# A change to a kernel

A Trainium2 kernel in raw Bass. Each change is traced through the code before it is run; then its result is given, and at the end why.

## The inputs

From the reference program:

~~~python
D_MODEL = 4096
BATCH = 1
SEQ = 512
DEPTH = 1
N_MEM = 256
D_MIX = D_MODEL
HEAD_DIM = 128
ATT_WIDTH = D_MIX // 2
ATT_HEADS = ATT_WIDTH // HEAD_DIM
ATT_KV_HEADS = 4
KV_WIDTH = ATT_KV_HEADS * HEAD_DIM
WINDOW = 128
BLOCK = 128
ROPE_THETA = 500000.0
ROT_DIM = HEAD_DIM // 4
LRU_WIDTH = D_MIX // 4
LRU_BLOCKS = 8
LRU_BLOCK_DIM = LRU_WIDTH // LRU_BLOCKS
CONV_WIDTH = 4
CONV_PAD = (2, 1)
LRU_C = 8.0
MEM_HEADS = 4
MEM_WIDTH = D_MIX // 4
MEM_HEAD_DIM = MEM_WIDTH // MEM_HEADS
EPS = 1e-6
SPLIT_WIDTHS = [ATT_WIDTH, KV_WIDTH, KV_WIDTH, LRU_WIDTH, MEM_WIDTH, ATT_WIDTH, LRU_WIDTH, MEM_WIDTH]
IN_WIDTH = sum(SPLIT_WIDTHS)
kernel_name = "hymba_bidir_swa_rglru_memxattn"
_drawn_inputs = setup_inputs
def setup_inputs(seed: int = 0) -> dict:
    key = jax.random.key(seed)
    ks = jax.random.split(key, 20)
    f32 = jnp.float32
    nrm = lambda k, shape, scale: jax.random.normal(k, shape, f32) * scale
    gain = lambda k, shape: 1.0 + 0.1 * jax.random.normal(k, shape, f32)
    u = jax.random.uniform(ks[11], (DEPTH, 2, LRU_WIDTH), f32, 0.9, 0.999)
    a0 = jnp.power(u, 1.0 / LRU_C)
    lam = jnp.log(a0) - jnp.log1p(-a0)
    return {
        "x": nrm(ks[0], (BATCH, SEQ, D_MODEL), 1.0),
        "mem": nrm(ks[1], (BATCH, N_MEM, D_MODEL), 1.0),
        "pre_norm_gain": gain(ks[2], (DEPTH, D_MODEL)),
        "w_in": nrm(ks[3], (DEPTH, D_MODEL, IN_WIDTH), D_MODEL ** -0.5),
        "att_sink": nrm(ks[4], (DEPTH, ATT_HEADS), 0.5),
        "conv_w": nrm(ks[5], (DEPTH, CONV_WIDTH, LRU_WIDTH), CONV_WIDTH ** -0.5),
        "conv_b": nrm(ks[6], (DEPTH, LRU_WIDTH), 0.02),
        "lru_w_a": nrm(ks[7], (DEPTH, 2, LRU_BLOCKS, LRU_BLOCK_DIM, LRU_BLOCK_DIM), LRU_BLOCK_DIM ** -0.5),
        "lru_b_a": nrm(ks[8], (DEPTH, 2, LRU_WIDTH), 0.02),
        "lru_w_x": nrm(ks[9], (DEPTH, 2, LRU_BLOCKS, LRU_BLOCK_DIM, LRU_BLOCK_DIM), LRU_BLOCK_DIM ** -0.5),
        "lru_b_x": nrm(ks[10], (DEPTH, 2, LRU_WIDTH), 0.02),
        "lru_lambda": lam,
        "mem_norm_gain": gain(ks[12], (DEPTH, D_MODEL)),
        "w_mem_kv": nrm(ks[13], (DEPTH, D_MODEL, 2 * MEM_WIDTH), D_MODEL ** -0.5),
        "att_out_gain": gain(ks[14], (DEPTH, ATT_WIDTH)),
        "lru_out_gain": gain(ks[15], (DEPTH, LRU_WIDTH)),
        "mem_out_gain": gain(ks[16], (DEPTH, MEM_WIDTH)),
        "w_out": nrm(ks[17], (DEPTH, D_MIX, D_MODEL), D_MIX ** -0.5),
        "post_norm_gain": gain(ks[18], (DEPTH, D_MODEL)),
    }
def setup_inputs(seed=0):
    import zlib
    import numpy as np
    out = dict(_drawn_inputs(seed))
    spreads = {}
    factors = {'att_sink': 8.0, 'lru_b_a': 38.373, 'lru_b_x': 23.35}
    for name, (base, spread) in spreads.items():
        noise = np.random.default_rng([zlib.crc32(name.encode()), seed]).standard_normal(out[name].shape)
        drawn = base * np.exp(spread * noise) if base else spread * noise
        out[name] = __import__('jax').numpy.asarray(drawn.astype(out[name].dtype))
    for name, factor in factors.items():
        out[name] = (out[name] * factor).astype(out[name].dtype)
    return out
~~~

## The kernel

This version passes the check below. Parts that the changes do not touch are left out, as marked.

~~~python
from contextlib import ExitStack, contextmanager
import numpy as np
import concourse.bass as bass
from concourse import mybir
F32 = mybir.dt.float32
F32R = mybir.dt.float32r
ALU = mybir.AluOpType
ACT = mybir.ActivationFunctionType
AX = mybir.AxisListType
P = 128
D_MODEL = 4096
SEQ = 512
N_MEM = 256
EPS = 1e-6
KT = D_MODEL // P
NT = 4
BW = NT * P
SB = SEQ // P
MB = N_MEM // P
# ... lines 20 to 24 left out
MEM_SCALE = float(MEM_D) ** -0.5
LRU_TILES = 8
LRU_C = 8.0
ROT = 32
MASKED = -1.0e30
FIRST = 1
B_XLRU, B_K, B_V, B_Q, B_QMEM, B_Z, B_OUT, B_END = 4, 6, 7, 8, 12, 14, 22, 30
# ... lines 32 to 35 left out
RING = 4
LEAD = 3
HEAD_AT = (1, 8, 15, 22)
TILE_AT = (0, 16)
MEMHEAD_AT = (1, 8, 15, 22)
# ... lines 41 to 47 stand in the diff
          g_att, g_lru, g_mem, w_out, post_g, rope_cos, rope_sin, band_mask, identity, out):
    ctx = ExitStack()
    with ctx:
        def sem(name):
            return ctx.enter_context(nc.semaphore(name))
        used = {}
        def at(offset, name, shape, dt=F32):
            used[name] = offset + 32 * ((int(np.prod(shape[1:])) + 7) // 8)
            return nc.alloc_sbuf_tensor_at(name, shape, dt, offset=offset)
# ... lines 57 to 64 left out
        HI = 32 * ((nc.sbuf_base + 31) // 32)
        LO = HI + KT * SEQ * 4
# ... lines 67 to 71 left out
        y_hi = at(HI, "y_hi", [P, KT, SEQ], F32R)
        y_lo = at(LO, "y_lo", [P, SB, D_MODEL], F32R)
        mem_rows = at(LO + 2 * D_MODEL * 4, "mem_rows", [P, MB, D_MODEL])
        x_fin = at(HI, "x_fin", [P, SB, D_MODEL])
        o_fin = at(LO, "o_fin", [P, SB, D_MODEL])
        top = nc.sbuf_usable_end
        W = Region(LO + KT * SEQ * 4, top)
        w_raw = W("w_raw", [P, RAW, BW])
        w_hi = W("w_hi", [P, RING, BW], F32R)
        w_lo = W("w_lo", [P, RING, BW], F32R)
# ... lines 82 to 88 stand in the diff
        cdec = W("cdec", [P, 2 * LRU_TILES])
        tiny = W("tiny", [P, 48])
        stage = W("stage", [P, NT, SEQ])
        sq_acc = W("sq_acc", [P, SEQ])
        sq_tmp = W("sq_tmp", [P, SEQ])
        at_side = W.now
        R = Region(at_side, top)
        par_rows = R("par_rows", [P, 2, P])
# ... lines 97 to 103 left out
        R.now = at_side + 20480
        m_rms = R("m_rms", [P, N_MEM])
        w_more = R("w_more", [P, MEM_RAW - RAW, BW])
        R = Region(at_side, top)
        r_bc = R("r_bc", [P, 3, SEQ])
        at_late = R.now
# ... lines 110 to 113 left out
        R = Region(at_mixer, top)
# ... lines 115 to 124 left out
        R = Region(at_mixer, top)
# ... lines 126 to 142 left out
        R = Region(at_late, top)
# ... lines 144 to 153 left out
        mp = R("mp", [P, SB, N_MEM])
        mpt_hi = R("mpt_hi", [P, MB, SEQ], F32R)
        mpt_lo = R("mpt_lo", [P, MB, SEQ], F32R)
        R = Region(at_late, top)
# ... lines 158 to 165 stand in the diff
            return nc.dram_tensor(name, shape, dt, kind="Internal").ap()
        kvT = scratch("kvT", [4 * BW, N_MEM])
        projT = scratch("projT", [10 * BW, SEQ])
        yT = scratch("yT", [D_MODEL, SEQ])
        gT_hi = scratch("gT_hi", [D_MODEL, SEQ])
        gT_lo = scratch("gT_lo", [D_MODEL, SEQ])
        o_rows = scratch("o_rows", [SEQ, D_MODEL])
        raw_in = [sem(f"raw_in{s}") for s in range(MEM_RAW)]
        hi_ready, lo_ready, unit_done = sem("hi_ready"), sem("lo_ready"), sem("unit_done")
        tile_done, act_evac, dve_evac = sem("tile_done"), sem("act_evac"), sem("dve_evac")
        sig_done, z_held = sem("sig_done"), sem("z_held")
        proj_stored, y_stored, g_stored = sem("proj_stored"), sem("y_stored"), sem("g_stored")
        ident_in, const_in, gain_in, par_in = (sem(n) for n in ("ident_in", "const_in", "gain_in", "par_in"))
        par_tr, par_ready = sem("par_tr"), sem("par_ready")
# ... lines 180 to 186 left out
        x_scl, x_trd, x_ev, u_split = (sem(n) for n in ("x_scl", "x_trd", "x_ev", "u_split"))
        swapped, rope_mul, rope_done = sem("swapped"), sem("rope_mul"), sem("rope_done")
        q_in, k_in, v_in = sem("q_in"), sem("k_in"), sem("v_in")
        q_hid, q_lod, k_hid, k_lod = (sem(n) for n in ("q_hid", "q_lod", "k_hid", "k_lod"))
        v_trd, v_hid, v_lod = sem("v_trd"), sem("v_hid"), sem("v_lod")
        scored, row_max, max_neg, sink_diff = (sem(n) for n in ("scored", "row_max", "max_neg", "sink_diff"))
        sink_set = sem("sink_set")
        exped, sink_exp, denom, recip, normed = (sem(n) for n in ("exped", "sink_exp", "denom", "recip", "normed"))
        p_trd, pt_hid, pt_lod, pv_done = (sem(n) for n in ("p_trd", "pt_hid", "pt_lod", "pv_done"))
        y_out, y_sq, y_acc, y_free = sem("y_out"), sem("y_sq"), sem("y_acc"), sem("y_free")
        l_zero, l_xin, l_win, conv = (sem(n) for n in ("l_zero", "l_xin", "l_win", "conv"))
        l_mm, l_sig, l_exp, l_asq, l_ix = (sem(n) for n in ("l_mm", "l_sig", "l_exp", "l_asq", "l_ix"))
        l_neg, l_mult, l_b, l_scan, l_sum = (sem(n) for n in ("l_neg", "l_mult", "l_b", "l_scan", "l_sum"))
# ... lines 200 to 202 left out
        m_scored, m_max, m_neg, m_exp, m_rec, m_norm = (
            sem(n) for n in ("m_scored", "m_max", "m_neg", "m_exp", "m_rec", "m_norm"))
        mp_trd, mp_hid, mp_lod, m_pv = (sem(n) for n in ("mp_trd", "mp_hid", "mp_lod", "m_pv"))
        r_sum, r_sqrt, r_ready = sem("r_sum"), sem("r_sqrt"), sem("r_ready")
# ... lines 207 to 214 stand in the diff
        block = ctx.enter_context(nc.Block())
        def f32(ap):
            return ap.bitcast(F32)
        def u_lo_tile(k):
# ... lines 219 to 224 stand in the diff
            if mem or (isinstance(B, int) and B < B_MEM_END):
                i = k % MEM_RAW
                return (w_raw[:, i, :] if i < RAW else w_more[:, i - RAW, :]), raw_in[i], \
                    16 * (KT // MEM_RAW * B + k // MEM_RAW + 1)
            before = B_MEM_END * KT // MEM_RAW
            return w_raw[:, k % RAW, :], raw_in[k % RAW], \
                16 * (KT // RAW * B + (before - B_MEM_END * KT // RAW + k // RAW + 1))
        def start_counts(eng, *sems):
            for s in sems:
                eng.sem_inc(s, FIRST)
        GATED = B_OUT - B_Z
        @block.sync
        def _(sp):
            half = D_MODEL // 2
            rows = lambda v: v.rearrange("a (t p) -> (a t) p", p=P)
            def mem_load(c):
                sp.dma_start(mem_rows[:, :, c * 512:(c + 1) * 512],
                             mem[0, :, c * 512:(c + 1) * 512].rearrange("(b p) n -> p b n", p=P)).then_inc(mem_in[c % 4], 16)
# ... lines 243 to 249 stand in the diff
                cols = slice(h * half, (h + 1) * half)
                sp.dma_start(x_rows[:, b, cols], x[0, b * P:(b + 1) * P, cols]).then_inc(xrow_in[b], 16)
            def weights(B, k, src, mem=False):
                place, loaded, _ = raw_slot(B, k, mem)
                if mem or (isinstance(B, int) and 32 * B + k < 32 * B_MEM_END + RAW):
                    if not (isinstance(B, int) and 32 * B + k < MEM_RAW):
                        sp.wait_ge(lo_ready, 32 * B + k - MEM_RAW + 1)
                else:
                    sp.wait_ge(lo_ready, 32 * B + k - RAW + 1)
                sp.dma_start(place, src).then_inc(loaded, 16)
            def w_block(B, mat, col, at_unit=None, mem=False):
                for k in range(KT):
                    if at_unit and mem:
                        at_unit(k)
                    weights(B, k, mat[0, k * P:(k + 1) * P, bass.ds(col * BW, BW)], mem)
                    if at_unit and not mem:
                        at_unit(k)
# ... lines 267 to 301 left out
                def go(k):
                    for i, s in enumerate(TILE_AT):
                        if k == s:
                            t = (B - B_LRU) * 2 + i
                            sp.wait_ge(l_zero, 2)
                            sp.wait_ge(proj_stored, 64 * B - 64)
                            sp.wait_ge(conv, FIRST + 4 * t)
                            sp.dma_start(l_in[:, 2:2 + SEQ], projT[bass.ds(t * P, P), :]).then_inc(l_xin, 16)
                            sp.wait_ge(l_mm, FIRST + 4 * t)
                            for which, w in enumerate((w_a, w_x)):
                                sp.dma_start(l_w[:, which, :, :],
                                             w[0, :, bass.ds(t, 1), :, :].rearrange("d t c e -> c (d t) e"))\
                                  .then_inc(l_win, 16)
# ... lines 315 to 320 left out
                def go(k):
                    g = B - B_ATT
                    if k == 0:
                        sp.wait_ge(proj_stored, 64 * B_Q)
                        sp.wait_ge(conv, FIRST + 4 * LRU_TILES)
                        sp.wait_ge(l_mm, FIRST + 4 * LRU_TILES)
                        sp.wait_ge(l_ix, FIRST + 2 * LRU_TILES)
                        sp.wait_ge(scored, FIRST + 16 * g)
                        sp.dma_start(k_raw[:, :], projT[bass.ds(g * P + 2 * BW, P), :]).then_inc(k_in, 16)
                    for i, s in enumerate(HEAD_AT):
                        if k == (1 if i == 0 else HEAD_AT[i - 1] + 9):
                            if i == 0:
                                sp.wait_ge(proj_stored, 64 * B - 64)
                            sp.wait_ge(scored, FIRST + 16 * g + 4 * i)
                            sp.dma_start(q_raw[:, :], projT[bass.ds(g * BW + (4 * BW + i * P), P), :])\
                              .then_inc(q_in, 16)
                    if k == 3:
                        sp.wait_ge(pv_done, FIRST + 4 * g)
                        sp.dma_start(v_raw[:, :], projT[bass.ds(g * P + 3 * BW, P), :]).then_inc(v_in, 16)
# ... lines 340 to 362 left out
            w_block(B_MEMATT, w_in, 10, mem_loads)
            def gate_loads(B):
                def go(k):
                    n = k - 9
                    if 0 <= n < NT:
                        if n == 0:
                            sp.wait_ge(y_stored, 16 * 32)
                        sp.wait_ge(g_mul, FIRST + 4 * (B - 15) + n)
                        if not (isinstance(B, int) and B == 15):
                            sp.wait_ge(g_norm, FIRST + 4 * (B - 15))
# ... lines 373 to 404 stand in the diff
                    sp.dma_start(out[0, c * P:(c + 1) * P, h * half:(h + 1) * half],
                                 o_fin[:, c, h * half:(h + 1) * half]).then_inc(stored, 16)
# ... lines 407 to 413 stand in the diff
                for n in range(NT):
                    if k == 0:
                        bank_free(n)
                    cols = slice(n * P, (n + 1) * P)
                    acc = G[n][:, 0:width]
                    pe.matmul(acc, w_hi[:, slot, cols], hi[:, k, :], start=(k == 0), stop=False)
                    pe.matmul(acc, w_hi[:, slot, cols], lo(k), start=False, stop=False)
                    mm = pe.matmul(acc, w_lo[:, slot, cols], hi[:, k, :], start=False, stop=(k == KT - 1))
                    if n == NT - 1:
                        mm.then_inc(unit_done, 1)
                    elif k == KT - 1:
                        mm.then_inc(tile_done, 1)
            def after_copy(B, gated=0):
                done = 2 * (B - gated) - 2
                def wait(n):
                    pe.wait_ge(dve_evac if n % 2 else act_evac, done + n // 2 + 1)
                return wait
            def after_gate(B):
                def wait(n):
                    pe.wait_ge(z_held, 4 * (B - 1 - B_Z) + n + 1)
                return wait
            def gemm(B, hi, lo, width=SEQ, bank_free=None, at_unit=None):
                for k in range(KT):
                    if at_unit:
# ... lines 438 to 445 stand in the diff
                if t % 4 == 0:
                    pe.wait_ge(mem_in[t // 4 % 4], 16 * (t // 16 + 1))
                if t >= 4:
                    pe.wait_ge(m_lod, t - 3)
                elif t == 2:
                    pe.wait_ge(par_ready, 1)
                for b in range(MB):
                    tr = pe.transpose(X[t % 4][:, b * P:(b + 1) * P], mem_rows[:, b, t * P:(t + 1) * P],
                                      ident[:, :])
                tr.then_inc(m_trd, 1)
# ... lines 456 to 458 left out
            def spread_rms(k):
                if k == 1:
# ... lines 461 to 463 left out
                    for b in range(MB):
                        mm = pe.matmul(X[0][:, b * P:(b + 1) * P], ones[:, :], m_diag[:, b, :], start=True, stop=True)
# ... lines 466 to 575 left out
            def mem_attention(k):
# ... lines 577 to 584 left out
                for h, s in enumerate(MEMHEAD_AT):
# ... lines 586 to 613 left out
                    if k == s + 7:
                        pe.wait_ge(m_norm, SB * h + SB)
                        pe.wait_ge(mv_lod, h + 1)
                        for b in range(MB):
                            for i in range(SB):
                                tr = pe.transpose(X[2 + b][:, i * P:(i + 1) * P], mp[:, i, b * P:(b + 1) * P],
                                                  ident[:, :])
                            tr.then_inc(mp_trd, 1)
            def mem_values(h):
                pe.wait_ge(mp_lod, 2 * h + 2)
                pe.wait_ge(m_exp, SB * h + SB)
                for t in range(2):
                    for b in range(MB):
# ... lines 627 to 629 left out
                        mm = pe.matmul(X[t][:, :], mv_lo[:, v], mpt_hi[:, b, :], start=False, stop=(b == MB - 1))
                    mm.then_inc(m_pv, 1)
            gemm(B_MEMATT, u_hi, u_lo_tile, at_unit=mem_attention)
            def mem_norm(k):
                if k == 2:
                    pe.wait_ge(y_acc, FIRST + 32)
                    pe.wait_ge(y_sq, FIRST + 32)
                    out_norm(2, r_bc[:, 2, :], 2)
            gemm(B_Z + 1, u_hi, u_lo_tile, bank_free=after_gate(B_Z + 1), at_unit=mem_norm)
            with pe.Fori(B_Z + 2, B_OUT) as B:
                gemm(B, u_hi, u_lo_tile, bank_free=after_gate(B))
# ... lines 641 to 672 stand in the diff
                if not (isinstance(B, int) and 32 * B + k < RING):
                    act.wait_ge(unit_done, 32 * B + k - RING + 1)
                act.copy(w_hi[:, k % RING, :], raw).then_inc(hi_ready, 1)
            def u_part(k):
                act.wait_ge(x_ev, FIRST + k + 1)
                act.copy(u_hi[:, k, :].rearrange("p (b n) -> p b n", b=SB), x_rows[:, :, k * P:(k + 1) * P])\
                   .then_inc(u_split, 1)
            def evac(B, width=SEQ):
                for n in (0, 2):
                    act.wait_ge(tile_done, 3 * B + n + 1)
                    act.copy(stage[:, n, 0:width], G[n][:, 0:width]).then_inc(act_evac, 1)
            def body(B, side=None, before=None, evacuate=evac):
                for j in range(LEAD, KT + LEAD):
                    b, k = (B, j) if j < KT else (B + 1, j - KT)
                    if before:
                        before(j)
                    if not (isinstance(B, int) and B == B_END - 1 and j >= KT):
                        split(b, k)
                    if side:
                        side(j - LEAD)
                evacuate(B)
            def proj_evac(B, width=SEQ):
                act.wait_ge(proj_stored, 64 * B)
                evac(B, width)
            def m_part(t):
                act.wait_ge(m_trd, t + 1)
# ... lines 699 to 705 stand in the diff
                split(0, k)
            def x_square(q):
                b, c = q // 4, q % 4
                act.wait_ge(xrow_in[b], 32)
                if q:
                    act.wait_ge(x_sq, q)
                act.activation(x_sqs[:, :], x_rows[:, b, c * 1024:(c + 1) * 1024], ACT.Square,
                               accum_out=x_ss[:, b, c:c + 1]).then_inc(x_sq, 1)
            def first_side(t):
                if t == 30:
                    act.wait_ge(m_stat, 20)
                    act.activation(m_rstd[:, :], m_mv[:, :, 1], ACT.Sqrt).then_inc(m_sqrt, 1)
# ... lines 718 to 733 left out
                def go(t):
                    if t % 2 == 1:
                        kt = 16 * (B - 2) + t // 2
                        act.wait_ge(x_trd, FIRST + kt + 1)
                        act.activation(x_rows[:, :, kt * P:(kt + 1) * P],
                                       X[(t // 2) % 4][:, :].rearrange("p (b n) -> p b n", b=SB), ACT.Copy,
                                       scale=gains[:, G_PRE + kt:G_PRE + kt + 1]).then_inc(x_ev, 1)
# ... lines 741 to 750 left out
            with act.Fori(B_LRU, B_ATT) as B:
                def lru(t):
                    for i, s in enumerate(TILE_AT):
                        T = 2 * (B - B_LRU) + i
# ... lines 755 to 841 left out
            def mem_attention(t):
# ... lines 843 to 854 left out
                for h, s in enumerate(MEMHEAD_AT):
# ... lines 856 to 867 left out
                    if t == s + 5:
                        for i in range(SB):
                            act.wait_ge(m_neg, 2 * h + i // 2 + 1)
                            act.wait_ge(mp_trd, 2 * h)
                            act.activation(mp[:, i, :], X[i // 2][:, (i % 2) * N_MEM:(i % 2 + 1) * N_MEM], ACT.Exp,
                                           bias=mrow[:, 4 + i:5 + i], scale=MEM_SCALE,
                                           accum_out=mrow[:, 8 + i:9 + i]).then_inc(m_exp, 1)
# ... lines 875 to 880 left out
            def gates(B, late=None):
                def go(t):
                    if late:
                        late(t)
                    if t >= 6 and t % 2 == 0 and t < 6 + 2 * NT:
                        n = (t - 6) // 2
                        at_g = 4 * (B - 1 - B_Z) + n
                        act.wait_ge(g_mul, FIRST + at_g + 1)
                        if n >= 2:
                            act.wait_ge(g_stored, 128 * (B - 1 - B_Z) + 32 * (n - 1))
                        else:
                            act.wait_ge(g_stored, 128 * (B - 1 - B_Z))
                        act.copy(g_hi[:, n % 2, :], g_y[:, n, :]).then_inc(g_hid, 1)
                return go
# ... lines 895 to 930 stand in the diff
                dve.tensor_tensor(w_lo[:, k % RING, :], raw_slot(B, k)[0], f32(w_hi[:, k % RING, :]),
                                  ALU.subtract).then_inc(lo_ready, 1)
            def u_part(k):
                dve.wait_ge(u_split, k + 1)
                dve.tensor_tensor(u_lo_tile(k), x_rows[:, :, k * P:(k + 1) * P],
                                  f32(u_hi[:, k, :]).rearrange("p (b n) -> p b n", b=SB), ALU.subtract)
            def evac(B, width=SEQ):
                for n in (1, 3):
                    if n == 1:
                        dve.wait_ge(tile_done, 3 * B + n + 1)
                    else:
                        dve.wait_ge(unit_done, 32 * B + 32)
                    dve.tensor_copy(stage[:, n, 0:width], G[n][:, 0:width]).then_inc(dve_evac, 1)
            def body(B, side=None, before=None, evacuate=evac):
                for j in range(LEAD, KT + LEAD):
                    b, k = (B, j) if j < KT else (B + 1, j - KT)
                    if before:
                        before(j)
                    if not (isinstance(B, int) and B == B_END - 1 and j >= KT):
                        split(b, k)
                    if side:
                        side(j - LEAD)
                evacuate(B)
# ... lines 954 to 1045 left out
            def lru(B, rope=None):
                def go(t):
                    if rope is not None:
                        rope_swap(B, rope, t)
                    for i, s in enumerate(TILE_AT):
                        T = 2 * (B - B_LRU) + i
# ... lines 1052 to 1199 left out
            def gates(B, which, late=None):
                def go(t):
                    if late:
                        late(t)
                    if t >= 5 and t < 5 + 2 * NT:
                        n = (t - 5) // 2
                        at_g = 4 * (B - 1 - B_Z) + n
                        if t % 2 == 1:
                            dve.wait_ge(gy_in[n], 16 * (B - B_Z))
                            dve.wait_ge(r_ready, which + 1)
                            dve.scalar_tensor_tensor(g_y[:, n, :], g_y[:, n, :],
                                                     gains[:, bass.ds(at_g + G_OUT, 1)] if not isinstance(B, int)
                                                     else gains[:, at_g + G_OUT:at_g + G_OUT + 1],
                                                     r_bc[:, which, :], ALU.mult, ALU.mult).then_inc(g_norm, 1)
                            dve.wait_ge(g_norm, FIRST + at_g + 1)
                            dve.wait_ge(z_held, at_g + 1)
                            dve.tensor_tensor(g_y[:, n, :], g_y[:, n, :], stage[:, n, :], ALU.mult)\
                               .then_inc(g_mul, 1)
                        else:
                            dve.wait_ge(g_hid, at_g + 1)
                            dve.tensor_tensor(g_lo[:, n % 2, :], g_y[:, n, :], f32(g_hi[:, n % 2, :]),
                                              ALU.subtract).then_inc(g_lod, 1)
                return go
            body(B_Z + 1, gates(B_Z + 1, 0, lambda t: rms(2) if t == 2 else None), evacuate=hold)
            with dve.Fori(B_Z + 2, B_Z + 5) as B:
                body(B, gates(B, 0), evacuate=hold)
# ... lines 1226 to 1287 stand in the diff
            def store(B, dst, width=SEQ, rope=None):
                if not (isinstance(B, int) and B == 0):
                    pool.wait_ge(proj_stored, 64 * B)
                for n in range(NT):
                    copied(B, n)
                    if width == N_MEM:
                        v = stage[:, n, 0:width]
                        pool.tensor_tensor(v, v, m_rms[:, :], ALU.mult).then_inc(kv_scaled, 1)
# ... lines 1296 to 1374 left out
            for i in range(8):
                pool.wait_ge(y_out, 16 + i + 1)
                pool.dma_start(yT[(24 + i) * P:(25 + i) * P, :], stage[:, 2, :]).then_inc(y_stored, 16)
                pool.wait_ge(y_sq, FIRST + 24 + i + 1)
                pool.wait_ge(y_acc, FIRST + 24 + i)
                pool.tensor_tensor(r_bc[:, 2, :], r_bc[:, 2, :], sq_tmp[:, :], ALU.add).then_inc(y_acc, 1)
            with pool.Fori(0, 8) as z:
                for n in range(NT):
                    for part, made, dst in ((g_hi, g_hid, gT_hi), (g_lo, g_lod, gT_lo)):
                        pool.wait_ge(made, (FIRST if made is g_lod else 0) + 4 * z + n + 1)
                        pool.sem_inc(passed, 1)
# ... lines 1386 to 1411 stand in the diff
def shape_constants():
    half = ROT // 2
    inv_freq = np.power(np.float32(500000.0), -np.arange(half, dtype=np.float32) * np.float32(2.0) / np.float32(ROT))
    ang = np.arange(SEQ, dtype=np.float32)[None, :] * inv_freq[:, None]
# ... lines 1416 to 1436 left out
~~~

## The check

Each version is built for the chip and then run in the instruction-level simulator with its race detector on. The run must end, and the outputs must be finite and agree with the reference within bounds. A version can fail by a data race, a semaphore race, a deadlock, NaN or inf, wrong values, a read of memory that it has not written, or a refusal by the build. The simulator fills memory that was never written with NaN and refuses most reads of bytes that still belong to an earlier tile. The race detector takes semaphore waits and drains, with what follows from them, as order. Queue order serves between TensorE's matmuls and transposes, except in the row-tile case below; on another engine it does not order a compute instruction's write after an earlier compute instruction's read, whatever the distance. It also counts as data races, when nothing orders them, two engines on one PSUM bank and 32-partition quadrant, reads included; two matmuls from different row tiles of one tiling mode into one bank and quadrant; and two Pool instructions in which different Q7 cores both read or both write the same 16 partitions, the cores being counted from each operand's start partition. A wait on an engine's compute instruction covers its earlier compute instructions. Most reads of SBUF or PSUM bytes last written under another tensor's name are refused, padding included.

## Change 1, to the kernel above

~~~diff
--- before.py
+++ after.py
@@ -41,7 +41,7 @@
 BAND = [(max(i - 1, 0), min(i + 1, SB - 1) - max(i - 1, 0) + 1) for i in range(SB)]
 PT_FIRST = (0, 1, 4, 7)
 PT_AT = (0, 2, 5, 8)
-G_MEM, G_PRE, G_OUT, G_POST = 0, 32, 64, 96
+G_MEM, G_PRE, G_OUT, N_GAINS = 0, 32, 64, 96
 PAR = 88
 C_CONVW, C_CONVB, C_BA, C_BX, C_LAM = 0, 32, 40, 56, 72
 def hymba(nc, x, mem, pre_g, w_in, sink, conv_w, conv_b, w_a, b_a, w_x, b_x, lam, mem_g, w_mem,
@@ -82,7 +82,7 @@
         ident = W("ident", [P, P])
         ones = W("ones", [P, P])
         mask = W("mask", [P, 3 * P])
-        gains = W("gains", [P, P])
+        gains = W("gains", [P, N_GAINS])
         par = W("par", [P, PAR])
         sinks = W("sinks", [P, HEADS])
         eps = W("eps", [P, 1])
@@ -158,8 +158,10 @@
         g_y = R("g_y", [P, NT, SEQ])
         g_hi = R("g_hi", [P, 2, SEQ], F32R)
         g_lo = R("g_lo", [P, 2, SEQ], F32R)
-        og = R("og", [P, 2, SEQ])
-        o_nat = R("o_nat", [P, SB, BW])
+        o_buf = R("o_buf", [P, 2, SB, BW])
+        post_row = R("post_row", [P, BW])
+        o_ss = R("o_ss", [P, SB, 8])
+        x_end = at(at_late, "x_end", [P, D_MODEL // 2])
         G = [ctx.enter_context(nc.psum_tensor(f"gemm{n}", [P, SEQ], F32)) for n in range(NT)]
         X = [ctx.enter_context(nc.psum_tensor(f"side{n}", [P, SEQ], F32)) for n in range(4)]
         def scratch(name, shape, dt=F32):
@@ -207,8 +209,8 @@
         gy_in = [sem(f"gy_in{n}") for n in range(NT)]
         g_norm, g_mul, g_hid, g_lod = (sem(n) for n in ("g_norm", "g_mul", "g_hid", "g_lod"))
         y_in = [sem(f"y_in{i}") for i in range(4)]
-        acc_zero, o_gain, o_sq, o_acc, o_trd = (sem(n) for n in ("acc_zero", "o_gain", "o_sq", "o_acc", "o_trd"))
-        on_act, on_dve, o_stored, o_free = sem("on_act"), sem("on_dve"), sem("o_stored"), sem("o_free")
+        acc_zero, post_in, o_sq, o_out = (sem(n) for n in ("acc_zero", "post_in", "o_sq", "o_out"))
+        o_stored, o_free = sem("o_stored"), sem("o_free")
         passed = sem("passed")
         fin_in, last_in = sem("fin_in"), sem("last_in")
         f_sum, f_sqrt, f_rs, f_done, stored = (sem(n) for n in ("f_sum", "f_sqrt", "f_rs", "f_done", "stored"))
@@ -219,6 +221,8 @@
             return u_lo[:, :, k * P:(k + 1) * P]
         def y_lo_tile(k):
             return y_lo[:, :, k * P:(k + 1) * P]
+        def column(tile, i):
+            return tile[:, i:i + 1] if isinstance(i, int) else tile[:, bass.ds(i, 1)]
         def m_lo_tile(k):
             return m_lo[:, k, :]
         def raw_slot(B, k, mem=False):
@@ -243,7 +247,7 @@
             mem_load(0)
             sp.dma_start(ident[:, :], identity).then_inc(ident_in, 16)
             for at_row, v in ((G_MEM, mem_g), (G_PRE, pre_g), (G_OUT, g_att), (G_OUT + 16, g_lru),
-                              (G_OUT + 24, g_mem), (G_POST, post_g)):
+                              (G_OUT + 24, g_mem)):
                 n = v.shape[1] // P
                 sp.dma_start(par_rows[at_row:at_row + n, 0, :], rows(v)).then_inc(gain_in, 16)
             def x_load(b, h):
@@ -373,32 +377,53 @@
                         sp.wait_ge(g_lod, FIRST + 4 * (B - 15))
                         sp.dma_start(g_y[:, n, :], yT[bass.ds((B - 15) * BW + n * P, P), :]).then_inc(gy_in[n], 16)
                 return go
-            with sp.Fori(B_Z + 1, B_OUT) as B:
+            with sp.Fori(B_Z + 1, B_OUT - 1) as B:
                 w_block(B, w_in, B - 4, gate_loads(B))
-            def y_loads(k):
+            def y_load(t):
+                sp.wait_ge(unit_done, 32 * (B_OUT - 1) + t + 1)
+                sp.wait_ge(g_stored, 128 * (t // NT + 1))
+                sp.dma_start(f32(y_hi[:, t, :]), gT_hi[t * P:(t + 1) * P, :]).then_inc(y_in[t // 8], 16)
+                sp.dma_start(f32(y_lo_tile(t)), gT_lo[t * P:(t + 1) * P, :].rearrange("p (b n) -> p b n", b=SB))\
+                  .then_inc(y_in[t // 8], 16)
+            def first_y_loads(k):
+                gate_loads(B_OUT - 1)(k)
+                if k >= 9:
+                    y_load(k - 9)
+            w_block(B_OUT - 1, w_in, B_OUT - 5, first_y_loads)
+            def post_load(B, k):
+                if k == 16:
+                    if not (isinstance(B, int) and B == B_OUT):
+                        sp.wait_ge(o_out, 4 * (B - B_OUT))
+                    sp.dma_start(post_row[:, :], post_g[0:1, bass.ds((B - B_OUT) * BW, BW)].partition_broadcast(P))\
+                      .then_inc(post_in, 16)
+            def last_y_loads(k):
                 gate_loads(B_OUT)(k)
-                tiles = (2 * k, 2 * k + 1) if k < 14 else (28, 29, 30, 31) if k == 22 else ()
-                for t in tiles:
-                    sp.wait_ge(unit_done, 32 * (B_OUT - 1) + t + 1)
-                    sp.wait_ge(g_stored, (128 * 7 if t < 28 else 128 * 8))
-                    sp.dma_start(f32(y_hi[:, t, :]), gT_hi[t * P:(t + 1) * P, :]).then_inc(y_in[t // 8], 16)
-                    sp.dma_start(f32(y_lo_tile(t)), gT_lo[t * P:(t + 1) * P, :].rearrange("p (b n) -> p b n", b=SB))\
-                      .then_inc(y_in[t // 8], 16)
-            w_block(B_OUT, w_out, 0, y_loads)
+                if k < 5:
+                    y_load(23 + k)
+                if k == 22:
+                    for t in range(28, KT):
+                        y_load(t)
+                post_load(B_OUT, k)
+            w_block(B_OUT, w_out, 0, last_y_loads)
             with sp.Fori(B_OUT + 1, B_END - 1) as B:
-                w_block(B, w_out, B - B_OUT)
-            def fin_load(c):
-                sp.wait_ge(unit_done, 32 * (B_END - 1) + 8 * c + 8)
+                w_block(B, w_out, B - B_OUT, lambda k: post_load(B, k))
+            def fin_load(j, loaded):
+                sp.wait_ge(unit_done, 32 * (B_END - 1) + 4 * j + 4)
                 sp.wait_ge(o_stored, 16 * 7)
-                sp.dma_start(x_fin[:, c, :], x[0, c * P:(c + 1) * P, :]).then_inc(last_in if c == 3 else fin_in, 16)
-                end = min((c + 1) * 1024, 7 * BW)
-                sp.dma_start(o_fin[:, :, c * 1024:end],
-                             o_rows[:, c * 1024:end].rearrange("(b p) n -> p b n", p=P)).then_inc(last_in if c == 3 else fin_in, 16)
+                c, cols = j // 2, slice((j % 2) * half, (j % 2 + 1) * half)
+                sp.dma_start(x_fin[:, c, cols], x[0, c * P:(c + 1) * P, cols]).then_inc(loaded, 16)
+                sp.dma_start(o_fin[:, :, j * BW:(j + 1) * BW],
+                             o_rows[:, j * BW:(j + 1) * BW].rearrange("(b p) n -> p b n", p=P)).then_inc(loaded, 16)
             def last_loads(k):
-                if k in (13, 21, 29):
-                    fin_load((k - 13) // 8)
+                post_load(B_END - 1, k)
+                if k == 4:
+                    sp.wait_ge(g_stored, 128 * 8)
+                    sp.dma_start(x_end[:, :], x[0, 3 * P:4 * P, half:2 * half]).then_inc(fin_in, 16)
+                if k >= 12 and k % 4 == 0:
+                    fin_load((k - 12) // 4, fin_in)
             w_block(B_END - 1, w_out, 7, last_loads)
-            fin_load(3)
+            fin_load(5, fin_in)
+            fin_load(6, last_in)
             for h in range(2):
                 for c in range(SB):
                     sp.wait_ge(f_done, SB * h + c + 1)
@@ -407,7 +432,7 @@
             sp.wait_ge(stored, 16 * 2 * SB)
         @block.tensor
         def _(pe):
-            start_counts(pe, l_mm, o_trd, p_trd, pv_done, scored, v_trd, x_trd)
+            start_counts(pe, l_mm, p_trd, pv_done, scored, v_trd, x_trd)
             def unit(B, k, hi, lo, width, bank_free):
                 pe.wait_ge(lo_ready, 32 * B + k + 1)
                 slot = k % RING
@@ -438,8 +463,8 @@
                         at_unit(k)
                     unit(B, k, hi, lo, width, bank_free or after_copy(B))
             pe.wait_ge(ident_in, 16)
-            pe.wait_ge(gain_in, 16 * 6)
-            pe.transpose(X[2][:, 0:P], par_rows[:, 0, :], ident[:, :]).then_inc(par_tr, 1)
+            pe.wait_ge(gain_in, 16 * 5)
+            pe.transpose(X[2][:, 0:N_GAINS], par_rows[0:N_GAINS, 0, :], ident[0:N_GAINS, 0:N_GAINS]).then_inc(par_tr, 1)
             def mem_transpose(t):
                 if t >= KT:
                     return
@@ -641,32 +666,35 @@
             def y_ready(k):
                 if k % 8 == 0:
                     pe.wait_ge(y_in[k // 8], 256)
-            gemm(B_OUT, y_hi, y_lo_tile, bank_free=after_gate(B_OUT), at_unit=y_ready)
-            def out_rows(B, n):
-                pe.wait_ge(o_gain, 4 * (B - 1 - B_OUT) + n + 1)
-                pe.wait_ge(on_act, FIRST + 2 * (B - 1 - B_OUT))
-                pe.wait_ge(on_dve, FIRST + 2 * (B - 1 - B_OUT))
-                for b in range(SB):
-                    tr = pe.transpose(X[n][:, b * P:(b + 1) * P], og[:, n % 2, b * P:(b + 1) * P], ident[:, :])
-                tr.then_inc(o_trd, 1)
-            def out_side(B):
-                def go(k):
-                    if 2 <= k < 2 + 2 * NT and k % 2 == 0:
-                        out_rows(B, (k - 2) // 2)
-                return go
-            with pe.Fori(B_OUT + 1, B_END - 1) as B:
-                gemm(B, y_hi, y_lo_tile, bank_free=after_copy(B, GATED), at_unit=out_side(B))
-            gemm(B_END - 1, y_hi, y_lo_tile, bank_free=after_copy(B_END - 1, GATED), at_unit=out_side(B_END - 1))
-            pe.wait_ge(o_acc, FIRST + 32)
-            for b in range(SB):
-                mm = pe.matmul(G[0][:, b:b + 1], sq_acc[:, b * P:(b + 1) * P], ones[:, 0:1], start=(b == 0),
-                               stop=(b == SB - 1), skip_group_check=True)
-            mm.then_inc(f_sum, 1)
-            for n in range(NT):
-                out_rows(B_END, n)
+            def out_gemm(B, bank_free, at_unit=None):
+                for k in range(KT):
+                    if at_unit:
+                        at_unit(k)
+                    pe.wait_ge(lo_ready, 32 * B + k + 1)
+                    slot = k % RING
+                    for n in range(SB):
+                        if k == 0:
+                            bank_free(n)
+                        hi, lo = y_hi[:, k, n * P:(n + 1) * P], y_lo[:, n, k * P:(k + 1) * P]
+                        acc = G[n][:, :]
+                        pe.matmul(acc, hi, w_hi[:, slot, :], start=(k == 0), stop=False)
+                        pe.matmul(acc, hi, w_lo[:, slot, :], start=False, stop=False)
+                        mm = pe.matmul(acc, lo, w_hi[:, slot, :], start=False, stop=(k == KT - 1))
+                        if n == SB - 1:
+                            mm.then_inc(unit_done, 1)
+                        elif k == KT - 1:
+                            mm.then_inc(tile_done, 1)
+            def after_out(B):
+                def wait(n):
+                    pe.wait_ge(o_out, 4 * (B - 1 - B_OUT) + n + 1)
+                    pe.wait_ge(o_sq, 4 * (B - 1 - B_OUT) + n + 1)
+                return wait
+            out_gemm(B_OUT, after_gate(B_OUT), y_ready)
+            with pe.Fori(B_OUT + 1, B_END) as B:
+                out_gemm(B, after_out(B))
         @block.scalar
         def _(act):
-            start_counts(act, l_sig, on_act, x_ev, y_sq)
+            start_counts(act, l_sig, x_ev, y_sq)
             def split(B, k):
                 raw, loaded, count = raw_slot(B, k)
                 act.wait_ge(loaded, count)
@@ -699,7 +727,7 @@
                 act.activation(m_hi[:, t, :], X[t % 4][:, 0:N_MEM], ACT.Copy,
                                scale=gains[:, G_MEM + t:G_MEM + t + 1]).then_inc(m_hid, 1)
             act.wait_ge(par_tr, 1)
-            act.copy(gains[:, :], X[2][:, 0:P]).then_inc(par_ready, 1)
+            act.copy(gains[:, :], X[2][:, 0:N_GAINS]).then_inc(par_ready, 1)
             act.wait_ge(par_ready, 1)
             for k in range(LEAD):
                 m_part(k)
@@ -895,36 +923,28 @@
             body(B_Z + 1, gates(B_Z + 1, lambda t: rms(2, 2, 1024.0) if t == 2 else None), evacuate=sigmoids)
             with act.Fori(B_Z + 2, B_OUT) as B:
                 body(B, gates(B), evacuate=sigmoids)
-            def out_evac(B):
-                act.wait_ge(g_mul, FIRST + 32)
-                act.wait_ge(o_gain, 4 * (B - B_OUT))
-                act.wait_ge(o_sq, 4 * (B - B_OUT))
-                evac(B)
-            body(B_OUT, gates(B_OUT), evacuate=out_evac)
-            def row_tiles(B, last=False):
-                def go(t):
-                    for n in (0, 2):
-                        if t == 2 + 2 * n:
-                            act.wait_ge(o_trd, FIRST + 4 * (B - 1 - B_OUT) + n + 1)
-                            if last:
-                                o = o_fin[:, :, 7 * BW + n * P:7 * BW + (n + 1) * P]
-                            else:
-                                act.wait_ge(o_free, FIRST + B - 1 - B_OUT)
-                                o = o_nat[:, :, n * P:(n + 1) * P]
-                            act.copy(o, X[n][:, :].rearrange("p (b n) -> p b n", n=P)).then_inc(on_act, 1)
-                return go
+            def out_squares(B):
+                o = B - B_OUT
+                for n in range(SB):
+                    if n < SB - 1:
+                        act.wait_ge(tile_done, 3 * B + n + 1)
+                    else:
+                        act.wait_ge(unit_done, 32 * B + 32)
+                    act.wait_ge(g_mul, FIRST + 32)
+                    if not (isinstance(B, int) and B == B_OUT):
+                        act.wait_ge(o_sq, 4 * o)
+                    act.activation(stage[:, n, :], G[n][:, :], ACT.Square,
+                                   accum_out=column(o_ss[:, n, :], o)).then_inc(o_sq, 1)
+            body(B_OUT, gates(B_OUT), evacuate=out_squares)
             with act.Fori(B_OUT + 1, B_END - 1) as B:
-                body(B, row_tiles(B), evacuate=out_evac)
-            body(B_END - 1, row_tiles(B_END - 1), evacuate=out_evac)
+                body(B, evacuate=out_squares)
+            body(B_END - 1, evacuate=out_squares)
             act.wait_ge(f_sum, 1)
-            act.activation(tiny[:, 0:SB], G[0][:, 0:SB], ACT.Sqrt, bias=eps[:, :],
+            act.activation(tiny[:, 0:SB], tiny[:, 0:SB], ACT.Sqrt, bias=eps[:, :],
                            scale=1.0 / D_MODEL).then_inc(f_sqrt, 1)
-            act.wait_ge(unit_done, 32 * B_END)
-            for t in (2, 6):
-                row_tiles(B_END, last=True)(t)
         @block.vector
         def _(dve):
-            start_counts(dve, conv, g_lod, g_mul, g_norm, k_lod, l_neg, l_scan, on_dve, pt_lod,
+            start_counts(dve, conv, g_lod, g_mul, g_norm, k_lod, l_neg, l_scan, pt_lod,
                          q_lod, row_max)
             def split(B, k):
                 dve.wait_ge(hi_ready, 32 * B + k + 1)
@@ -1226,62 +1246,45 @@
             with dve.Fori(B_Z + 5, B_Z + 7) as B:
                 body(B, gates(B, 1), evacuate=hold)
             body(B_OUT - 1, gates(B_OUT - 1, 2), evacuate=hold)
-            def out_evac(B):
-                dve.wait_ge(o_gain, 4 * (B - B_OUT))
-                dve.wait_ge(o_sq, 4 * (B - B_OUT))
-                evac(B)
-            body(B_OUT, gates(B_OUT, 2), evacuate=out_evac)
-            def out_gain(B, n):
-                at_o = 4 * (B - 1 - B_OUT) + n
-                if n % 2:
-                    dve.wait_ge(dve_evac, 2 * (B - 1 - GATED) + n // 2 + 1)
-                else:
-                    dve.wait_ge(act_evac, 2 * (B - 1 - GATED) + n // 2 + 1)
-                dve.wait_ge(o_trd, FIRST + 4 * (B - 1 - B_OUT) + max(n - 1, 0))
-                dve.tensor_scalar(og[:, n % 2, :], stage[:, n, :], gains[:, bass.ds(at_o + G_POST, 1)]
-                                  if not isinstance(B, int) else gains[:, at_o + G_POST:at_o + G_POST + 1],
-                                  None, ALU.mult).then_inc(o_gain, 1)
-            def row_tile(B, n, last=False):
-                dve.wait_ge(o_trd, FIRST + 4 * (B - 1 - B_OUT) + n + 1)
-                if last:
-                    o = o_fin[:, :, 7 * BW + n * P:7 * BW + (n + 1) * P]
-                else:
-                    dve.wait_ge(o_free, FIRST + B - 1 - B_OUT)
-                    o = o_nat[:, :, n * P:(n + 1) * P]
-                dve.tensor_copy(o, X[n][:, :].rearrange("p (b n) -> p b n", n=P)).then_inc(on_dve, 1)
-            def out_side(B):
-                def go(t):
-                    for n in range(NT):
-                        if t == 1 + 2 * n:
-                            out_gain(B, n)
-                        if t == 2 + 2 * n and n % 2:
-                            row_tile(B, n)
+            def out_rows(B, buffer=None):
+                def go(_):
+                    o = B - B_OUT
+                    for n in range(SB):
+                        if n < SB - 1:
+                            dve.wait_ge(tile_done, 3 * B + n + 1)
+                        else:
+                            dve.wait_ge(unit_done, 32 * B + 32)
+                        if n == 0:
+                            dve.wait_ge(post_in, 16 * o + 16)
+                            if buffer is not None and not (isinstance(B, int) and B == B_OUT):
+                                dve.wait_ge(o_free, o)
+                        dst = o_fin[:, n, 7 * BW:8 * BW] if buffer is None else o_buf[:, buffer, n, :]
+                        dve.tensor_tensor(dst, G[n][:, :], post_row[:, :], ALU.mult).then_inc(o_out, 1)
                 return go
-            with dve.Fori(B_OUT + 1, B_END - 1) as B:
-                body(B, out_side(B), evacuate=out_evac)
-            body(B_END - 1, out_side(B_END - 1), evacuate=out_evac)
-            for n in range(NT):
-                out_gain(B_END, n)
-                if n == 2:
-                    row_tile(B_END, 1, last=True)
-            row_tile(B_END, 3, last=True)
+            body(B_OUT, gates(B_OUT, 2), evacuate=out_rows(B_OUT, 0))
+            with dve.Fori(0, 3) as pair:
+                body(2 * pair + (B_OUT + 1), evacuate=out_rows(2 * pair + (B_OUT + 1), 1))
+                body(2 * pair + (B_OUT + 2), evacuate=out_rows(2 * pair + (B_OUT + 2), 0))
+            body(B_END - 1, evacuate=out_rows(B_END - 1))
+            dve.wait_ge(o_sq, 32)
+            dve.reduce_sum(tiny[:, 0:SB], o_ss[:, :, :], AX.X).then_inc(f_sum, 1)
             dve.wait_ge(f_sqrt, 1)
             dve.reciprocal(tiny[:, 16:16 + SB], tiny[:, 0:SB]).then_inc(f_rs, 1)
             dve.wait_ge(f_rs, 1)
             half = D_MODEL // 2
-            dve.wait_ge(on_act, FIRST + 16)
-            dve.wait_ge(on_dve, FIRST + 16)
-            dve.wait_ge(fin_in, 16 * 2 * 3)
+            dve.wait_ge(o_out, 32)
+            dve.wait_ge(fin_in, 16 * 13)
             for h in range(2):
                 for c in range(SB):
                     if h == 0 and c == 3:
                         dve.wait_ge(last_in, 32)
                     cols = slice(h * half, (h + 1) * half)
+                    x_part = x_end[:, :] if h == 1 and c == 3 else x_fin[:, c, cols]
                     dve.scalar_tensor_tensor(o_fin[:, c, cols], o_fin[:, c, cols], tiny[:, 16 + c:17 + c],
-                                             x_fin[:, c, cols], ALU.mult, ALU.add).then_inc(f_done, 1)
+                                             x_part, ALU.mult, ALU.add).then_inc(f_done, 1)
         @block.gpsimd
         def _(pool):
-            start_counts(pool, l_b, l_ix, o_acc, y_acc, y_free, o_free, rope_done)
+            start_counts(pool, l_b, l_ix, y_acc, y_free, o_free, rope_done)
             pool.memset(sq_acc[:, :], 0.0).then_inc(acc_zero, 1)
             def copied(B, n):
                 pool.wait_ge(dve_evac if n % 2 else act_evac, 2 * B + n // 2 + 1)
@@ -1386,26 +1389,17 @@
                         pool.dma_start(dst[bass.ds(z * BW + n * P, P), :], f32(part[:, n % 2, :]))\
                             .then_inc(g_stored, 16)
                     pool.wait_ge(g_stored, 128 * z + 32 * n + 32)
-            pool.wait_ge(r_sum, 1)
-            pool.memset(sq_acc[:, :], 0.0).then_inc(acc_zero, 1)
-            pool.wait_ge(acc_zero, 2)
-            def squares(o, n):
-                pool.wait_ge(dve_evac if n % 2 else act_evac, 2 * (o + B_Z) + n // 2 + 1)
-                pool.wait_ge(o_acc, FIRST + 4 * o + n)
-                pool.tensor_tensor(sq_tmp[:, :], stage[:, n, :], stage[:, n, :], ALU.mult).then_inc(o_sq, 1)
-                pool.wait_ge(o_sq, 4 * o + n + 1)
-                pool.tensor_tensor(sq_acc[:, :], sq_acc[:, :], sq_tmp[:, :], ALU.add).then_inc(o_acc, 1)
-            with pool.Fori(0, 7) as o:
-                for n in range(NT):
-                    squares(o, n)
-                pool.wait_ge(on_act, FIRST + 2 * o + 2)
-                pool.wait_ge(on_dve, FIRST + 2 * o + 2)
-                pool.dma_start(o_rows[:, bass.ds(o * BW, BW)].rearrange("(b p) n -> p b n", p=P), o_nat[:, :, :])\
-                    .then_inc(o_stored, 16)
+            def out_store(o, buffer):
+                pool.wait_ge(o_out, 4 * o + 4)
+                pool.sem_inc(passed, 1)
+                pool.dma_start(o_rows[:, bass.ds(o * BW, BW)].rearrange("(b p) n -> p b n", p=P),
+                               o_buf[:, buffer, :, :]).then_inc(o_stored, 16)
                 pool.wait_ge(o_stored, 16 * o + 16)
                 pool.sem_inc(o_free, 1)
-            for n in range(NT):
-                squares(7, n)
+            with pool.Fori(0, 3) as pair:
+                out_store(2 * pair, 0)
+                out_store(2 * pair + 1, 1)
+            out_store(6, 0)
 _INS = ["x", "mem", "pre_norm_gain", "w_in", "att_sink", "conv_w", "conv_b", "lru_w_a", "lru_b_a", "lru_w_x",
         "lru_b_x", "lru_lambda", "mem_norm_gain", "w_mem_kv", "att_out_gain", "lru_out_gain", "mem_out_gain",
         "w_out", "post_norm_gain"]
~~~

### Trace

1. Hunks in order.
- `G_POST` gives way to `N_GAINS = 96`; `gains` is `[P, 96]`.
- `og`, `o_nat` give way to `o_buf [P,2,SB,BW]`, `post_row`, `o_ss [P,SB,8]`; `x_end` sits at `at_late`.
- Semaphores `post_in`, `o_out` added; `o_gain`, `o_acc`, `o_trd`, `on_act`, `on_dve` removed.
- Helper `column`.
- Five gain loads instead of six.
- SP: `y_load` starts in block 21; `post_load`; `fin_load(j)` in 512-column pieces; `x_end` load.
- PE: start counts; `gain_in` 80; 96-row transpose into `X[2]`; `out_gemm` with y stationary, banks `G[0..3]`, `after_out`.
- ACT: `gains` copy of 96 columns; `out_squares` reads `G[n]`, writes `stage`, `o_ss`; Sqrt in place on `tiny`.
- DVE: `out_rows` reads `G[n]`, writes `o_buf` or `o_fin`; `reduce_sum`; `fin_in` 208.
- Pool: squares removed; `out_store` alternates buffers.

2. Gain path. Five DMAs give `gain_in` 80, equal to `16 * 5`. Rows loaded: 32 + 32 + 16 + 8 + 8 = 96, so rows 0..95 are written. The transpose takes `par_rows[0:96, 0, :]` (96 × 128) and gives 128 × 96, the shape of `X[2][:, 0:N_GAINS]`. `G_OUT + at_g` reaches 64 + 31 = 95, inside `gains`.

3. Space. Old: `og` 4096 B and `o_nat` 8192 B. New: `o_buf` 16384, `post_row` 2048, `o_ss` 128, a growth of 6272 B, less 128 B from `gains`. Other regions are left out, so the total cannot be formed. `x_end` is 8192 B, exactly `g_y` (4 × 512 × 4).

4. Operands of `out_gemm`. Stationary `y_hi[:, k, n*P:(n+1)*P]` is 128 × 128 and moving `w_hi[:, slot, :]` is 128 × 512, both F32R. The output is 512 fp32, one bank. `y_lo_tile(t)` stores tile t, block b at `y_lo[:, b, t*P:(t+1)*P]`, which `y_lo[:, n, k*P:(k+1)*P]` reads back. The output is tokens × columns, and `post_row` scales columns. DVE takes one PSUM input only, which is legal.

5. `y_load`. Block 21: k = 9..31 loads t = 0..22. Block 22: k = 0..4 loads 23..27, k = 22 loads 28..31. Each `y_in[i]` gets 8 × 32 = 256. Does `unit_done >= 672 + t + 1` block weights it needs? At k = 9, t = 0 needs unit (21,0), whose weights were issued nine steps before; a lag of at least 9 holds throughout. `g_stored >= 128 * (t // 4 + 1)`: t = 22 needs z = 5, gated in block 20; t = 24..27 needs 896, z = 6, gated at t ≤ 12 of block 21; t = 28 needs z = 7, loaded at k = 9..12 of block 22, before k = 22. PE first needs `y_in[3]` at k = 24. No cycle appears.

6. `post_row`. For B = 23, k = 16, SP waits `o_out >= 4`, all four DVE reads of block 22. DVE waits `post_in >= 16 * o + 16`: 16 for o = 0, 128 for o = 7, eight loads. The next load cannot issue until the earlier one was consumed, so the count is unambiguous. `post_row` and `o_ss` overlay earlier mixer tiles of the `at_late` region; their last readers are in lines left out.

7. `o_buf`. `o_free` starts at 1 and rises after each store lands. For o = 1 (buffer 1) the wait `o_free >= 1` is met at once, with buffer 1 unused. For o = 2 (buffer 0) `o_free >= 2` means store 0 landed. For o = 6 (buffer 0) `>= 6` means store 4 landed, the last user of buffer 0. DVE's loop gives B = 23→1, 24→0, up to 28→0; Pool stores o = 0→0, 1→1, up to 6→0. The parities match, and seven stores give `o_stored` 112 = `16 * 7`.

8. PE reuse of the banks. `after_out(23)` with n = 0 waits `o_out >= 1` and `o_sq >= 1`; for B = 29, n = 3 it waits 28 on both. Both readers precede the overwrite. Removing Pool's squares leaves ACT as the only incrementer of `o_sq`, reaching 32.

9. ACT against DVE on `G[n]`. Before the change, in `evac`, ACT read only banks 0 and 2 (`for n in (0, 2)`) and DVE only 1 and 3 (`for n in (1, 3)`). Now both loop over all four.
- ACT, B = 22, n = 0: `act.wait_ge(tile_done, 67)`, `act.wait_ge(g_mul, 33)`, then `act.activation(stage[:, 0, :], G[0][:, :], ACT.Square, ...)`.
- DVE, B = 22, n = 0: `dve.wait_ge(tile_done, 67)`, `dve.wait_ge(post_in, 16)`, then `dve.tensor_tensor(dst, G[0][:, :], post_row[:, :], ALU.mult)`.
Does either wait on the other? ACT's waits are `tile_done`, `unit_done`, `g_mul` and its own `o_sq`; it never waits on `o_out`. `g_mul` 33 comes from DVE's gate at t = 11, well before `out_rows`. DVE's waits are `tile_done`, `unit_done`, `post_in`, `o_free`; `o_sq` appears only after the last block.
Is there an indirect order? In `body`, DVE's last split is (23,2), which waits `hi_ready` from ACT's split (23,2); ACT issues that before `evacuate`, so it covers no Square. ACT's split (23,2) waits `unit_done >= 736 + 2 - 4 + 1 = 735`, a PE event not behind any `o_out`. PE's waits on `o_out` come in block 23 and order only later work.
Both reads cover all 128 partitions of one bank and are released by the same PE increment. The Trainium skill's page "PSUM — Partial Sum Buffer" states that a ScalarE read paired with a VectorE read on one bank and quadrant raises a collision, and the check counts two engines on one bank and quadrant as a data race, reads included. The pair is unordered at B = 22, n = 0, and again on each of the 32 tiles.

10. Final loads. `fin_load(j)` waits unit `4j + 3` of block 29. `x_fin[:, c, half]` is 8192 B at offset j × 8192, which is `y_hi` tiles 4j..4j+3. `o_fin` columns j × 512 onward overlay `y_lo` tiles 4j..4j+3. `fin_in`: `x_end` 16, j = 0..4 at k = 12..28 and j = 5 give 6 × 32, total 208 = `16 * 13`. `last_in` 32 brings x for c = 3, h = 0, but also `o_fin` columns 3072..3583, read first at h = 1, after that wait. `x_end` overwrites `g_y` after `g_stored >= 1024`, which follows `g_hid` and `g_lod`, the last readers. DVE's write to `o_fin[:, 0, 3584:4096]` follows `tile_done` of tile 0, the last reader of `y_lo[:, 0]`.

11. Norm tail. `o_ss[:, n, o]` is written for all 4 × 8 entries before `o_sq >= 32`; `f_sum`, `f_sqrt`, `f_rs` chain the reduce, the Sqrt and the reciprocal. A register-indexed `accum_out` through `column` is new; the Trainium skill does not say whether the build accepts it.

12. Weighing. Counts, shapes and buffer parities close. Space and the dynamic `accum_out` stay open as possible refusals that the printed lines do not show. The fault of step 9 holds on every schedule, since nothing links the two readers of `G[0]`, and it is met at the first output block. The forecast is a data race on a PSUM bank between ScalarE's Square and VectorE's multiply.

Verdict before the run: it fails with a data race (chance of passing: 4 in 100).

### Result

The version failed with a data race.

~~~text
PsumBankConflict: PSUM bank conflict (core 0): DVE READ(gemm0) and the earlier Activation READ(gemm0) both use PSUM bank 0, partitions 0-31, and nothing orders them: the earlier instruction is Activation instruction #1312 and engine DVE is only synchronized with Activation instructions through #1311.
Prior Instruction I-11926 : ACT Activation wait:S[g_mul]>=33 out=[dt.float32@stage_71_set:[[2048, 128], [1, 512]], dt.float32@o_ss_130_set:[[32, 128], [1, 1]]] in=[dt.float32@gemm0_set:[[512, 128], [1, 512]], 0, 1, 0] func=ActivationFunctionType.Square  update:S[o_sq]++1
Current Instruction I-15341 : DVE TensorTensor wait:S[post_in]>=16 out=[dt.float32@o_buf_128_set:[[4096, 128], [1, 512]]] in=[dt.float32@gemm0_set:[[512, 128], [1, 512]], dt.float32@post_row_129_set:[[512, 128], [1, 512]]] op=AluOpType.mult  update:S[o_out]++1
~~~

## Trying a fix

Step 9 of the trace already found this fault. Activation #1312, the Square that waits `g_mul` 33, and the DVE multiply that waits `post_in` 16 both read `gemm0`. DVE is synchronized only through #1311. A repair can make the multiply of each tile wait for that tile's Square through `o_sq`.

~~~diff
--- before.py
+++ after.py
@@ -1259,4 +1259,5 @@
                             if buffer is not None and not (isinstance(B, int) and B == B_OUT):
                                 dve.wait_ge(o_free, o)
+                        dve.wait_ge(o_sq, 4 * o + n + 1)
                         dst = o_fin[:, n, 7 * BW:8 * BW] if buffer is None else o_buf[:, buffer, n, :]
                         dve.tensor_tensor(dst, G[n][:, :], post_row[:, :], ALU.mult).then_inc(o_out, 1)
~~~

For tile n of block o, `o_sq` reaches 4 * o + n + 1 only when that tile's Square ends, so all 32 pairs of readers become ordered. `out_squares` never waits on `o_out`, and its `g_mul` 33 precedes the first `out_rows`, so no cycle forms. PE reuses a bank after both readers. The added wait takes no space. The remaining risk is a second fault, such as an overlay at `at_late` whose earlier readers are left out; it seems moderate. Chance of passing: 84 in 100.

The patched version passed the check.

The pass confirms the forecast: `dve.wait_ge(o_sq, 4 * o + n + 1)` makes each multiply wait for its Square, with no cycle. The check found no second fault; the patched version was not run on a chip. The patch cures the fault by real order and undoes no line of the change. It gives up the overlap of both readers on one bank; VectorE can still read bank n while ScalarE reads bank n + 1.

## Why change 1 failed

The check's rule decides: two engines on one PSUM bank and quadrant race unless something orders them, reads included. The Trainium skill's page "PSUM — Partial Sum Buffer" agrees, and on a chip the results can suffer: overlapping ScalarE and VectorE reads raise `PSUM_COLLISION` and mostly return wrong data. Before the change, `evac` gave ScalarE banks `(0, 2)` and VectorE `(1, 3)`, so the two engines never shared an accumulator there.

The trace in hindsight. The forecast before the run was right, and step 9 decided it. The runs also settle two doubts: the build accepted the space growth of step 3 and the register-indexed `accum_out` through `column` of step 11, and the patched version keeps both. Step 6 left the overlay of `post_row` and `o_ss` to left-out lines; the patched version leaves those tiles unchanged, and the check raised nothing there.

To carry over. When a change puts two engines on one PSUM bank and quadrant, reads included, check that a wait or a chain of waits orders one access after the other's completion; a shared wait on the matmul does not order its two readers.
